# Casting one sixth of the expert weight tiles to bf16 in DRAM during the dense FFN stages, for use in the expert stage

A Trainium2 kernel in raw Bass for eight cores, reviewed for correctness before it was run.

## The reference

~~~python
import math
import jax
import jax.numpy as jnp
from jax import lax
import numpy as np
D_MODEL = 2048
BATCH = 4
SEQ = 2048
DEPTH = 2
CTX_LEN = 256
GRID_W = 64
N_DENSE_LAYERS = (DEPTH + 1) // 2
N_MOE_LAYERS = DEPTH // 2
EPS = 1e-6
POOL_WINDOWS = (2, 4, 8, 16)
POOL_GROUPS = len(POOL_WINDOWS)
POOL_WIDTH = D_MODEL // 2
POOL_GROUP_DIM = POOL_WIDTH // POOL_GROUPS
SGU_WIDTH = D_MODEL // 2
SGU_GROUPS = 8
SGU_GROUP_DIM = SGU_WIDTH // SGU_GROUPS
CHUNK = 128
DIFF_HEADS = D_MODEL // 256
DIFF_QK_DIM = 64
DIFF_V_DIM = 2 * DIFF_QK_DIM
DIFF_WIDTH = DIFF_HEADS * DIFF_V_DIM
ROPE_BASE = 10000.0
Q_BLOCK = 128
N_BRANCHES = 3
OFF_A = 0
OFF_B = OFF_A + POOL_WIDTH
OFF_Q = OFF_B + 2 * SGU_WIDTH
OFF_K = OFF_Q + DIFF_HEADS * 2 * DIFF_QK_DIM
OFF_V = OFF_K + DIFF_HEADS * 2 * DIFF_QK_DIM
OFF_G = OFF_V + DIFF_WIDTH
IN_WIDTH = OFF_G + N_BRANCHES * D_MODEL
D_FF = 5632
N_EXPERTS = 8
TOP_K = 2
D_FF_EXPERT = D_MODEL * 7 // 2
kernel_name = 'hybrid_pool_sgu_diffattn_moe_dit'
def rms_norm(x, g):
    xf = x.astype(jnp.float32)
    y = xf * lax.rsqrt(jnp.mean(xf * xf, axis=-1, keepdims=True) + EPS)
    return (y * g.astype(jnp.float32)).astype(x.dtype)
def layer_norm(x, g):
    xf = x.astype(jnp.float32)
    mu = jnp.mean(xf, axis=-1, keepdims=True)
    var = jnp.mean(jnp.square(xf - mu), axis=-1, keepdims=True)
    return ((xf - mu) * lax.rsqrt(var + EPS) * g.astype(jnp.float32)).astype(x.dtype)
def modulate(h, shift, scale):
    return h * (1 + scale) + shift
def axial_rope_tables(rows):
    half = DIFF_QK_DIM // 2
    inv_freq = jnp.power(ROPE_BASE, -jnp.arange(0, half, 2, dtype=jnp.float32) / half)
    row = jnp.repeat(jnp.arange(rows, dtype=jnp.float32), GRID_W)
    col = jnp.tile(jnp.arange(GRID_W, dtype=jnp.float32), rows)
    ang_r = row[:, None] * inv_freq[None, :]
    ang_c = col[:, None] * inv_freq[None, :]
    ang = jnp.concatenate([ang_r, ang_r, ang_c, ang_c], axis=-1)
    return jnp.cos(ang), jnp.sin(ang)
def rotate_half(y):
    y1, y2 = jnp.split(y, 2, axis=-1)
    return jnp.concatenate([-y2, y1], axis=-1)
def apply_axial_rope(x, cos, sin):
    xr, xc = jnp.split(x, 2, axis=-1)
    rotated = jnp.concatenate([rotate_half(xr), rotate_half(xc)], axis=-1)
    return x * cos.astype(x.dtype) + rotated * sin.astype(x.dtype)
def multiscale_pool(a, w_pool, pool_scale):
    B, S, _ = a.shape
    af = a.astype(jnp.float32)
    cs = jnp.concatenate([jnp.zeros((B, 1, POOL_WIDTH), jnp.float32), jnp.cumsum(af, axis=1)], axis=1)
    t = jnp.arange(S)
    outs = []
    for g, w in enumerate(POOL_WINDOWS):
        lo = jnp.clip(t - w // 2, 0, S)
        hi = jnp.clip(t + w - w // 2, 0, S)
        sl = slice(g * POOL_GROUP_DIM, (g + 1) * POOL_GROUP_DIM)
        csg = cs[..., sl]
        cnt = (hi - lo).astype(jnp.float32)[None, :, None]
        outs.append((csg[:, hi] - csg[:, lo]) / cnt - af[..., sl])
    pooled = jnp.stack(outs, axis=2).astype(a.dtype)
    mixed = jnp.einsum('bsgc,gcd->bsgd', pooled, w_pool)
    return mixed.reshape(B, S, POOL_WIDTH) * pool_scale
def chunk_sgu(z, norm_g, w_s, b_s):
    B, S, _ = z.shape
    z = jax.nn.gelu(z)
    u, v = z[..., :SGU_WIDTH], z[..., SGU_WIDTH:]
    v = layer_norm(v, norm_g)
    v = v.reshape(B, S // CHUNK, CHUNK, SGU_GROUPS, SGU_GROUP_DIM)
    mixed = jnp.einsum('gpq,bnqgc->bnpgc', w_s, v) + b_s.T[None, None, :, :, None]
    return u * mixed.reshape(B, S, SGU_WIDTH)
def qk_heads(cols):
    B, S, _ = cols.shape
    return cols.reshape(B, S, DIFF_HEADS, 2, DIFF_QK_DIM).transpose(3, 0, 2, 1, 4)
def v_heads(cols):
    B, S, _ = cols.shape
    return cols.reshape(B, S, DIFF_HEADS, DIFF_V_DIM).transpose(0, 2, 1, 3)
def diff_attend(q, k, v, lam):
    _, B, H, Sq, dh = q.shape
    nb = Sq // Q_BLOCK
    scale = 1.0 / math.sqrt(DIFF_QK_DIM)
    qb = q.reshape(2, B, H, nb, Q_BLOCK, dh).transpose(3, 0, 1, 2, 4, 5)
    def one_block(qblk):
        s = jnp.einsum('ibhqd,ibhkd->ibhqk', qblk, k).astype(jnp.float32) * scale
        p = jax.nn.softmax(s, axis=-1)
        a = p[0] - lam * p[1]
        return jnp.einsum('bhqk,bhkd->bhqd', a.astype(v.dtype), v)
    o = lax.map(one_block, qb)
    return o.transpose(1, 2, 0, 3, 4).reshape(B, H, Sq, DIFF_V_DIM)
def diff_output(o, subln_g, lambda_init):
    B, H, S, _ = o.shape
    o = rms_norm(o, subln_g) * (1.0 - lambda_init)
    return o.transpose(0, 2, 1, 3).reshape(B, S, DIFF_WIDTH)
def merge_branches(p, a_out, b_out, c_out, w_pa, w_pb, w_pc, w_o):
    g = jax.nn.sigmoid(p[..., OFF_G:])
    ga, gb, gc = g[..., :D_MODEL], g[..., D_MODEL:2 * D_MODEL], g[..., 2 * D_MODEL:]
    merged = ga * (a_out @ w_pa) + gb * (b_out @ w_pb) + gc * (c_out @ w_pc)
    return merged @ w_o
def swiglu(h, w1, w3, w2):
    return (jax.nn.silu(h @ w1) * (h @ w3)) @ w2
def moe_swiglu(h, w_router, w1, w3, w2):
    logits = (h @ w_router).astype(jnp.float32)
    top_vals, top_idx = lax.top_k(logits, TOP_K)
    weights = jax.nn.softmax(top_vals, axis=-1)
    combine = jnp.sum(jax.nn.one_hot(top_idx, N_EXPERTS, dtype=jnp.float32) * weights[..., None], axis=-2)
    out = jnp.zeros_like(h)
    for e in range(N_EXPERTS):
        out = out + combine[..., e:e + 1].astype(h.dtype) * swiglu(h, w1[e], w3[e], w2[e])
    return out
def setup_inputs(seed: int = 0) -> dict:
    key = jax.random.key(seed)
    ks = iter(jax.random.split(key, 40))
    def nrm(shape, scale):
        return jax.random.normal(next(ks), shape, jnp.float32) * scale
    L, D = DEPTH, D_MODEL
    return {
        'x': nrm((BATCH, SEQ, D), 1.0),
        'c': nrm((BATCH, D), 1.0),
        'ctx': nrm((BATCH, CTX_LEN, D), 1.0),
        'c_ctx': nrm((D,), 1.0),
        'w_mod': nrm((L, D, 6 * D), 0.5 * D ** -0.5),
        'b_mod': nrm((L, 6 * D), 0.02),
        'norm1_g': 1.0 + nrm((L, D), 0.1),
        'norm2_g': 1.0 + nrm((L, D), 0.1),
        'w_in': nrm((L, D, IN_WIDTH), D ** -0.5),
        'pool_w': nrm((L, POOL_GROUPS, POOL_GROUP_DIM, POOL_GROUP_DIM), POOL_GROUP_DIM ** -0.5),
        'pool_scale': 1.0 + nrm((L, POOL_WIDTH), 0.1),
        'sgu_norm_g': 1.0 + nrm((L, SGU_WIDTH), 0.1),
        'sgu_w': nrm((L, SGU_GROUPS, CHUNK, CHUNK), CHUNK ** -0.5),
        'sgu_b': 1.0 + nrm((L, SGU_GROUPS, CHUNK), 0.1),
        'lambda_q1': nrm((L, DIFF_QK_DIM), 0.1),
        'lambda_k1': nrm((L, DIFF_QK_DIM), 0.1),
        'lambda_q2': nrm((L, DIFF_QK_DIM), 0.1),
        'lambda_k2': nrm((L, DIFF_QK_DIM), 0.1),
        'attn_subln_g': 1.0 + nrm((L, DIFF_V_DIM), 0.1),
        'w_proj_a': nrm((L, POOL_WIDTH, D), POOL_WIDTH ** -0.5),
        'w_proj_b': nrm((L, SGU_WIDTH, D), SGU_WIDTH ** -0.5),
        'w_proj_c': nrm((L, DIFF_WIDTH, D), DIFF_WIDTH ** -0.5),
        'w_o': nrm((L, D, D), D ** -0.5),
        'ffn_w1': nrm((N_DENSE_LAYERS, D, D_FF), D ** -0.5),
        'ffn_w3': nrm((N_DENSE_LAYERS, D, D_FF), D ** -0.5),
        'ffn_w2': nrm((N_DENSE_LAYERS, D_FF, D), D_FF ** -0.5),
        'moe_router': nrm((N_MOE_LAYERS, D, N_EXPERTS), D ** -0.5),
        'moe_w1': nrm((N_MOE_LAYERS, N_EXPERTS, D, D_FF_EXPERT), D ** -0.5),
        'moe_w3': nrm((N_MOE_LAYERS, N_EXPERTS, D, D_FF_EXPERT), D ** -0.5),
        'moe_w2': nrm((N_MOE_LAYERS, N_EXPERTS, D_FF_EXPERT, D), D_FF_EXPERT ** -0.5),
        'final_norm_g': 1.0 + nrm((D,), 0.1),
    }
def reference(x, c, ctx, c_ctx, w_mod, b_mod, norm1_g, norm2_g, w_in, pool_w, pool_scale,
              sgu_norm_g, sgu_w, sgu_b, lambda_q1, lambda_k1, lambda_q2, lambda_k2, attn_subln_g,
              w_proj_a, w_proj_b, w_proj_c, w_o, ffn_w1, ffn_w3, ffn_w2,
              moe_router, moe_w1, moe_w3, moe_w2, final_norm_g):
    S = x.shape[1]
    ROWS = S // GRID_W
    cos, sin = axial_rope_tables(ROWS)
    for l in range(DEPTH):
        last = l == DEPTH - 1
        lambda_init = 0.8 - 0.6 * math.exp(-0.3 * l)
        mod = jax.nn.silu(c) @ w_mod[l] + b_mod[l]
        sh1, sc1, gt1, sh2, sc2, gt2 = jnp.split(mod[:, None, :], 6, axis=-1)
        mod_c = jax.nn.silu(c_ctx) @ w_mod[l] + b_mod[l]
        csh1, csc1, cgt1, csh2, csc2, cgt2 = jnp.split(mod_c, 6, axis=-1)
        lam = (jnp.exp(jnp.sum(lambda_q1[l] * lambda_k1[l]).astype(jnp.float32))
               - jnp.exp(jnp.sum(lambda_q2[l] * lambda_k2[l]).astype(jnp.float32)) + lambda_init)
        h = modulate(rms_norm(x, norm1_g[l]), sh1, sc1)
        hc = modulate(rms_norm(ctx, norm1_g[l]), csh1, csc1)
        p = h @ w_in[l]
        q = apply_axial_rope(qk_heads(p[..., OFF_Q:OFF_K]), cos, sin)
        k = apply_axial_rope(qk_heads(p[..., OFF_K:OFF_V]), cos, sin)
        v = v_heads(p[..., OFF_V:OFF_G])
        if last:
            pc_kv = hc @ w_in[l][:, OFF_K:OFF_G]
            kc = qk_heads(pc_kv[..., :OFF_V - OFF_K])
            vc = v_heads(pc_kv[..., OFF_V - OFF_K:])
        else:
            pc = hc @ w_in[l]
            kc = qk_heads(pc[..., OFF_K:OFF_V])
            vc = v_heads(pc[..., OFF_V:OFF_G])
        k_all = jnp.concatenate([k, kc], axis=3)
        v_all = jnp.concatenate([v, vc], axis=2)
        c_out = diff_output(diff_attend(q, k_all, v_all, lam), attn_subln_g[l], lambda_init)
        a_out = multiscale_pool(p[..., OFF_A:OFF_B], pool_w[l], pool_scale[l])
        b_out = chunk_sgu(p[..., OFF_B:OFF_Q], sgu_norm_g[l], sgu_w[l], sgu_b[l])
        x = x + gt1 * merge_branches(p, a_out, b_out, c_out, w_proj_a[l], w_proj_b[l], w_proj_c[l], w_o[l])
        if not last:
            qc = qk_heads(pc[..., OFF_Q:OFF_K])
            cc_out = diff_output(diff_attend(qc, kc, vc, lam), attn_subln_g[l], lambda_init)
            ac_out = multiscale_pool(pc[..., OFF_A:OFF_B], pool_w[l], pool_scale[l])
            bc_out = chunk_sgu(pc[..., OFF_B:OFF_Q], sgu_norm_g[l], sgu_w[l], sgu_b[l])
            ctx = ctx + cgt1 * merge_branches(pc, ac_out, bc_out, cc_out,
                                              w_proj_a[l], w_proj_b[l], w_proj_c[l], w_o[l])
        h2 = modulate(rms_norm(x, norm2_g[l]), sh2, sc2)
        if l % 2 == 0:
            e = l // 2
            x = x + gt2 * swiglu(h2, ffn_w1[e], ffn_w3[e], ffn_w2[e])
            if not last:
                hc2 = modulate(rms_norm(ctx, norm2_g[l]), csh2, csc2)
                ctx = ctx + cgt2 * swiglu(hc2, ffn_w1[e], ffn_w3[e], ffn_w2[e])
        else:
            e = l // 2
            x = x + gt2 * moe_swiglu(h2, moe_router[e], moe_w1[e], moe_w3[e], moe_w2[e])
            if not last:
                hc2 = modulate(rms_norm(ctx, norm2_g[l]), csh2, csc2)
                ctx = ctx + cgt2 * moe_swiglu(hc2, moe_router[e], moe_w1[e], moe_w3[e], moe_w2[e])
    return rms_norm(x, final_norm_g)
~~~

## The kernel before

This version passed the check below.

Parts that the change does not touch are left out, as marked.

~~~python
import numpy as np
import concourse.bass as bass
import concourse.mybir as mybir
from concourse.bass_utils import run_bass_kernel_spmd
F32 = mybir.dt.float32
BF16 = mybir.dt.bfloat16
U32 = mybir.dt.uint32
I32 = mybir.dt.int32
AF = mybir.ActivationFunctionType
ALU = mybir.AluOpType
AX = mybir.AxisListType
D = 2048
KC = 16
NH = 8
INW = 12288
EPS = 1e-6
NE = 8
FULL_CFG = dict(SEQ=2048, CTX=256, DFF=5632, DFFE=7168)
ARENA32 = 53200
NR = 8
COLS = {"A": (0, 2), "U": (2, 2), "VS": (4, 2), "Q": (6, 2), "K": (8, 2), "V": (10, 2), "G": (12, 12)}
LAM_INIT = [0.8 - 0.6 * float(np.exp(-0.3 * l)) for l in range(2)]
class Sig:
    def __init__(self, sem):
        self.sem = sem
        self.base = 0
        self.n = 0
    def one(self):
        self.n += 1
        return self.sem, 1
    def dma(self):
        self.n += 16
        return self.sem, 16
    def more(self, v):
        self.n += v
        return self.sem, v
    def at(self, v):
        assert v > 0
        return self.sem, self.base + v
    def landed(self, k):
        return self.at(16 * k)
    def last(self):
# ... lines 43 to 46 left out
class Turn:
    def __init__(self, sem):
        self.sem = sem
    def one(self):
        return self.sem, 1
    def dma(self):
        return self.sem, 16
    def at(self, v):
        assert v > 0
        return self.sem, v
    def taken(self, v):
        return self.sem, -v
class Tile:
    def __init__(self, name, off, pieces):
        self.name, self.off, self.blks = name, off, []
        o = 0
        for n, mc in pieces:
            for a in range(0, n, 512):
                self.blks.append((o + a, min(512, n - a), mc))
            o += n
        self.n = o
        self.cols = slice(off, off + o)
def build(cfg, debug_outs=()):
    SEQ, CTX, DFF, DFFE = cfg["SEQ"], cfg["CTX"], cfg["DFF"], cfg["DFFE"]
    T = SEQ // 2
    NTT = T // 128
    NF = DFFE // 128
    NFD = DFF // 128
    W2F = NFD // 4
    NK = SEQ + CTX
    nc = bass.Bass("TRN2", target_bir_lowering=False)
    def din(name, shape, dt=F32):
        return nc.dram_tensor(name, list(shape), dt, kind="ExternalInput").ap()
    def dscr(name, shape, dt):
        kind = "ExternalOutput" if name in debug_outs else "Internal"
        return nc.dram_tensor(name, list(shape), dt, kind=kind).ap()
    OWN = Tile("own", 0, [(T, 0)])
    CTXT = Tile("ctx", T, [(CTX, 1)])
    OTH = Tile("oth", T + CTX, [(T, 0)])
    MAIN = Tile("main", 0, [(T, 0), (CTX, 1)])
    ALL = Tile("all", 0, [(T, 0), (CTX, 1), (T, 0)])
    xin = din("xT", [D, NK])
    cvec = din("cvec", [128, KC, 2])
    w_mod = din("w_mod", [2, 96, 128, 2048])
    b_mod = din("b_mod", [2, 128, 96])
    n1g = din("n1g", [2, 128, KC])
    n2g = din("n2g", [2, 128, KC])
    w_in = din("w_in", [2, 96, 128, 2048])
    pool_w = din("pool_w", [2, 128, 2048])
    pool_sc = din("pool_sc", [2, 128, 8])
    sgu_ng = din("sgu_ng", [2, 1024])
    sgu_wT = din("sgu_wT", [2, 128, 1024])
    sgu_b = din("sgu_b", [2, 1024])
    lamv = din("lamv", [2, 4, 64])
    subln = din("subln", [2, 128])
    w_pr = din("w_pr", [2, 8, 3, 128, 2048])
    w_o = din("w_o", [2, KC, 128, 2048])
    ffn_w13 = din("ffn_w13", [NFD, 2, 128, 2048])
    ffn_w2 = din("ffn_w2", [KC, 4, 128, W2F * 128])
    router = din("router", [128, KC, NE])
    moe_w = din("moe_w", [NE, 3 * NF, 128, 2048])
    route_c = din("route_c", [128, 8 + 8 + 64 + 8])
    tri = din("tri", [128, 128])
    fngr = din("fngr", [D])
    rope_t = din("rope", [2, 128, 2 * T])
    cmat = din("cmat", [2, 128, 128])
    hmask = din("hmask", [128, 4])
    pedge = din("pedge", [3, 128, 4, 16])
    out_tok = nc.dram_tensor("out_tok", [T, D], F32, kind="ExternalOutput").ap()
    xs = dscr("xs", [D, NK], F32)
    a_s = dscr("a_s", [1024, NK], F32)
    KT = dscr("KT", [NH, 128, NK], BF16)
    VV = dscr("VV", [NK, 1024], BF16)
    u_s = dscr("u_s", [1024, NK], BF16)
    vn_s = dscr("vn_s", [NK, 1024], BF16)
    q_s = dscr("q_s", [1024, NK], BF16)
    g_s = dscr("g_s", [6144, NK], BF16)
    ao_s = dscr("ao_s", [1024, NK], BF16)
    bo_s = dscr("bo_s", [1024, NK], BF16)
    co_s = dscr("co_s", [1024, NK], BF16)
    x_tok = dscr("x_tok", [T, D], F32)
    x_sorted = dscr("x_sorted", [NE * T, D], BF16)
    y_sorted = dscr("y_sorted", [NE * T, D], F32)
    arena_t = nc.alloc_sbuf_tensor("arena", [128, ARENA32], F32)
    psall = nc.alloc_psum_tensor("psall", [128, 8 * 512], F32)
    PS = [psall[:, i * 512:(i + 1) * 512] for i in range(8)]
    sigs = {}
    def sig(name):
        if name not in sigs:
            sigs[name] = Sig(nc.alloc_semaphore(name))
        return sigs[name]
    ring_landed = [Sig(nc.alloc_semaphore("ring_landed%d" % i)) for i in range(NR)]
    ring_free = Sig(nc.alloc_semaphore("ring_free"))
    ring_taken = [0]
    def ring_tiles(n):
        k = ring_taken[0]
        ring_taken[0] += n
        return k
    def arrived(k):
        return ring_landed[k % NR].landed(k // NR + 1)
    def weights(e, k, src):
        if k >= NR:
            e.wait_ge(*ring_free.at(k - NR + 1))
        n = src.shape[-1]
        e.dma_start(out=ring[k % NR][:, 0:n], in_=src).then_inc(ring_landed[k % NR].sem, 16)
    joined = {n: Sig(nc.alloc_semaphore("joined_" + n)) for n in ("tensor", "scalar", "vector", "sync")}
    def stage(pe=None, act=None, dve=None, pool=None, sp=None, join=True):
        for f, on in ((pool, block.gpsimd), (pe, block.tensor), (act, block.scalar), (dve, block.vector), (sp, block.sync)):
            if f:
                on(f)
        for s in sigs.values():
            s.settle()
        if join:
            for name, on in (("tensor", block.tensor), ("scalar", block.scalar), ("vector", block.vector), ("sync", block.sync)):
                def leave(e, name=name):
                    e.drain().then_inc(*joined[name].one())
                on(leave)
            for name, on in (("tensor", block.tensor), ("scalar", block.scalar), ("vector", block.vector), ("sync", block.sync)):
                def enter(e, name=name):
                    for other in joined:
                        if other != name:
                            e.wait_ge(*joined[other].last())
                on(enter)
    class Arena:
        off = 0
        base = 0
        def alloc(self, shape, dt):
            ne = int(np.prod(shape))
            n32 = (ne + 1) // 2 if dt == BF16 else ne
            n32 = (n32 + 7) // 8 * 8
            a = arena_t[:, self.off:self.off + n32]
            self.off += n32
            assert self.off <= ARENA32, ("arena overflow", self.off)
            if dt != F32:
                a = a.bitcast(dt)
            a = a[:, 0:ne]
            if len(shape) == 2:
                a = a.rearrange("p (a b) -> p a b", a=shape[0])
            elif len(shape) == 3:
                a = a.rearrange("p (a b c) -> p a b c", a=shape[0], b=shape[1])
            elif len(shape) == 4:
                a = a.rearrange("p (a b c d) -> p a b c d", a=shape[0], b=shape[1], c=shape[2])
            return a
    A = Arena()
    ones32 = A.alloc([128], F32)
    ident32 = A.alloc([128], F32)
    identbf = A.alloc([128], BF16)
    hmask_t = A.alloc([4], F32)
    modv = A.alloc([2, 2, 6, KC], F32)
    lam_t = A.alloc([2, 2], F32)
    subg_t = A.alloc([2, 128], F32)
# ... lines 198 to 229 left out
    def stage_mod():
# ... lines 231 to 238 left out
        vself, ls_summed, ls_exped = sig("dve_self"), sig("dve_out"), sig("act_out")
        k0 = ring_tiles(32)
        def sp(e):
            e.dma_start(out=cv, in_=cvec).then_inc(*cv_landed.dma())
# ... lines 243 to 248 left out
        def pool(e):
            for i in range(32):
                weights(e, k0 + i, w_mod[0, i])
        def act(e):
            e.wait_ge(*cv_landed.landed(1))
            e.activation(out=sc_t, in_=cv, func=AF.Silu).then_inc(*silu_done.one())
            for l in range(2):
                e.wait_ge(*ls_summed.at(l + 1))
                e.activation(out=ls[:, l], in_=ls[:, l], func=AF.Exp).then_inc(*ls_exped.one())
        def pe(e):
            e.wait_ge(*silu_done.at(1))
            for v in range(2):
                for j in range(16):
                    mod_tile(e, k0 + 16 * v + j, PS[v], j, int(j > 0)).then_inc(*mm_done.one())
                e.drain().then_inc(*ring_free.one())
        def dve(e):
            e.wait_ge(*small_landed.landed(13))
            e.tensor_copy(out=identbf, in_=ident32).then_inc(*vself.one())
            e.memset(eps_t, EPS).then_inc(*vself.one())
# ... lines 268 to 282 left out
    def stage_win(l, src):
        A.off = A.base
        NB, NS, NV = 7, 4, 12
        H = A.alloc([KC, NK], BF16)
        xoff = A.off
        X = [A.alloc([KC, 512], F32) for _ in range(2)]
# ... lines 289 to 307 left out
        NBLK = len(blks)
        own = OWN.blks
        edge = own + [(OTH.off, 8, 0), (OTH.off + T - 8, 8, 0)]
        ranges = {k: blks if l == 0 or k in "KV" else own for k in COLS}
        ranges["A"] = blks if l == 0 else edge
        groups, vblock, held = [], {}, []
        mods, nmod = {}, 0
        k0 = ring_tiles(0)
        for kind in ("V", "A", "K", "Q", "VS", "U", "G"):
            b0, nbb = COLS[kind]
# ... lines 318 to 355 left out
        BT = next(b for b in (6, 5, 4) if ntv % b == 0)
# ... lines 357 to 410 left out
        def pool(e):
            for i, t in enumerate(held):
                weights(e, k0 + i, w_in[l, t] if t >= 0 else w_mod[(31 - t) // 96, (31 - t) % 96])
        def total(e, b):
            o, nb, mc = blks[b]
# ... lines 416 to 456 left out
        def squares(e, b):
            o, nb, mc = blks[b]
            for kc in range(KC):
                i = KC * b + kc
                if kc % 4 == 0:
                    e.wait_ge(*x_landed[b % 2][kc // 4].landed(b // 2 + 1))
                if i >= 2:
                    e.wait_ge(*sq_added.at(i - 1))
# ... lines 465 to 475 left out
        def evict(e, u):
# ... lines 477 to 488 left out
            elif kind == "A":
                k = s32[u]
                if k >= 2:
                    e.wait_ge(*a_sent[k % 2].landed(k // 2))
                e.activation(out=sta[k % 2][:, 0:nb], in_=PS[u % NB][:, 0:nb], func=AF.Copy).then_inc(*evicted.one())
            else:
                k = s16[u]
                if k >= NS:
                    e.wait_ge(*out_sent[k % NS].landed(k // NS))
                w = 512 if kind == "V" else nb
                func = {"U": AF.Gelu, "G": AF.Sigmoid}.get(kind, AF.Copy)
# ... lines 500 to 547 left out
        def rope(e, u):
# ... lines 549 to 560 left out
            if s >= NS:
                e.wait_ge(*out_sent[s % NS].landed(s // NS))
            e.tensor_tensor(out=st16[s % NS][:, 0:nb], in0=a1, in1=a2, op=ALU.add).then_inc(*roped.one())
        def normalise(e, k):
# ... lines 565 to 567 left out
        def finish(e, k):
# ... lines 569 to 572 left out
            if k == 0:
                e.wait_ge(*ngt_landed.landed(1))
            for tt in range(k * BT, (k + 1) * BT):
                v = vg[tt % NV]
                e.tensor_scalar(out=v, in0=v, scalar1=mvv[:, tt, 0:1], scalar2=mvv[:, tt, 3:4], op0=ALU.subtract, op1=ALU.mult).then_inc(*vself.one())
                if tt >= 2:
                    e.wait_ge(*vn_sent[tt % 2].landed(tt // 2))
                e.wait_ge(*vself.last())
                e.tensor_tensor(out=stn[tt % 2], in0=v, in1=ngt, op=ALU.mult).then_inc(*vn_done.one())
        def dve(e):
            add(e, 0)
            for b in range(NBLK):
                if b + 1 < NBLK:
                    add(e, b + 1)
                scale(e, b)
            e.wait_ge(*small_landed.landed(1))
            for u in range(nv0, len(groups)):
                for i, k in mods.get(u, ()):
# ... lines 591 to 608 left out
    def stage_mid(l):
# ... lines 610 to 626 left out
        U = A.alloc([8, qn], BF16)
# ... lines 628 to 630 left out
        P = [A.alloc([2, qn], BF16) for _ in range(4)]
# ... lines 632 to 648 left out
        NS, NI = len(steps), len(items)
# ... lines 650 to 710 left out
        NT = NS + 16
# ... lines 712 to 762 left out
        def sp(e):
# ... lines 764 to 773 left out
            for j in range(NS + 1):
                for h in range(NH):
                    if h >= 1 and h + 1 < NH and j == first[h * len(qblks)] + 2:
                        load_head(e, h + 1)
                    if h < NH - 1 and j == min(NS, drawn[(h + 1) * len(qblks) - 1] + 12):
                        store_head(e, h)
                    if fill and j == first[h * len(qblks)] + 6:
# ... lines 781 to 799 left out
        def scores(e, j):
# ... lines 801 to 803 left out
            if j == first[h * len(qblks)]:
                e.wait_ge(*head_landed[h % 2].landed(3 * (h // 2 + 1)))
            if j >= 2:
                e.wait_ge(*exped.at(j - 1))
# ... lines 808 to 811 left out
        def values(e, j):
# ... lines 813 to 821 left out
            for a in range(na):
                s, q = a // nq, a % nq
                last = c == len(kcs) - 1 and (a % 3 == 2 or a == na - 1)
                m = e.matmul(PS[4 + a // 3][:, a % 3 * 129:a % 3 * 129 + 129], lhsT=e2[j % NE2][:, s, q * 128:(q + 1) * 128],
                             rhs=vb[h % 2][:, kcs[c], 0:129], start=False, stop=last)
            m.then_inc(*av_mm.one())
        def side_pe(e, ev):
# ... lines 829 to 837 left out
            elif ev[0] == "sgu":
                tt, gh = ev[1:]
                if gates[ev] == 0:
                    e.wait_ge(*arrived(k_sgu))
                e.wait_ge(*vn_landed[tt % 3].landed(tt // 3 + 1))
                for gg in range(4):
                    g = gh * 4 + gg
# ... lines 845 to 875 left out
        def act(e):
            roots = {}
            for i in range(NI):
                roots.setdefault(min(drawn[i] + 4, NS - 1), []).append(i)
            for j in range(NS):
                i, c = steps[j]
# ... lines 882 to 912 left out
        def side_dve(e, ev):
            n = nth[ev]
            e.wait_ge(*side_mm.at(n + 1))
            if ev[0] == "turn":
                h, o, nb, kcs = items[ev[1]]
                if o == qblks[0][1] and h >= 2:
                    e.wait_ge(*out_sent[h % 2].landed(h // 2))
                e.tensor_copy(out=cst[h % 2][:, o:o + nb], in_=PS[7].bitcast(BF16)[:, 0:nb]).then_inc(*side_read.one())
                e.wait_ge(*side_read.last())
# ... lines 922 to 929 left out
            else:
                g, dd, bi = ev[1:]
                r, (name, o, nb), k = 2 * g + dd, qblks[bi], st_of[ev]
                if k >= 3:
                    e.wait_ge(*st_sent[k % 3].landed(k // 3))
                e.tensor_scalar(out=st[k % 3][:, 0:nb], in0=PS[7][:, 0:nb], scalar1=psc[:, r:r + 1], scalar2=None, op0=ALU.mult).then_inc(*side_read.one())
                e.wait_ge(*side_read.last())
                e.drain().then_inc(*side_out.one())
        def pool_ops(e):
            for k, (c, t) in enumerate(jobs):
                g, n, a = c // 2, t.n, ab[k % 2]
                L = n + 16
                mi = {"own": 0, "oth": 2}.get(t.name)
                p, p_ = P[g][:, c % 2], t.off
                e.wait_ge(*a_landed[k % 2].landed(3 * (k // 2 + 1)))
                if k >= 1:
                    e.wait_ge(*pooled.at(k))
# ... lines 947 to 984 left out
        def dve(e):
# ... lines 986 to 988 left out
            if fill:
                e.memset(zrow, 0.0).then_inc(*zrow_set.one())
            e.wait_ge(*small_landed.landed(3))
            e.wait_ge(*u_landed.landed(1))
            ops = pool_ops(e)
            for j in range(NT + 1):
# ... lines 995 to 1009 left out
    def x_home(n):
        off = A.off
        A.off = ARENA32 - KC * n
        X = A.alloc([KC, n], F32)
        A.off = off
        return X
    def stage_merge(l, t, src):
# ... lines 1017 to 1019 left out
        X = x_home(n)
        acc = A.alloc([n], F32)
        M = A.alloc([KC, n], BF16)
        NG, NB = 3, 8
# ... lines 1024 to 1029 left out
        BR = [A.alloc([8, n], BF16) for _ in range(3)]
# ... lines 1031 to 1036 left out
        NPG = KC * nbk * 3
        k0 = ring_tiles(24)
        k1 = ring_tiles(KC)
        def pool(e):
            for i in range(24):
                weights(e, k0 + i, w_pr[l, i // 3, i % 3])
            for jj in range(KC):
                weights(e, k1 + jj, w_o[l, jj])
        def sp(e):
            for i, s in enumerate((ao_s, bo_s, co_s)):
# ... lines 1047 to 1057 left out
        def pe(e):
            for i in range(3):
                e.wait_ge(*br_landed[i].landed(1))
            u = 0
            for jp in range(8):
                for xi in range(3):
                    e.wait_ge(*arrived(k0 + 3 * jp + xi))
                for c in range(2):
                    for o, nb, mc in blks:
                        for xi in range(3):
                            w = ring[(k0 + 3 * jp + xi) % NR].rearrange("p (a b) -> p a b", a=8)
                            if u >= NB:
                                e.wait_ge(*gated.at(u - NB + 1))
# ... lines 1071 to 1109 left out
        def dve(e):
            u = k = 0
            for j in range(KC):
                e.wait_ge(*g_landed[j % NG].landed(j // NG + 1))
                g = gb[j % NG]
                for o, nb, mc in blks:
# ... lines 1116 to 1127 left out
                    e.wait_ge(*gated.at(u + 3))
                    e.tensor_tensor(out=M[:, j, o:o + nb], in0=t1, in1=t2, op=ALU.add).then_inc(*merged.one())
                    u += 3
                    k += 1
            v = 0
            for jj in range(KC):
                if jj % 4 == 0:
                    e.wait_ge(*x_landed[jj // 4].landed(1))
                for o, nb, mc in blks:
                    x = X[:, jj, o:o + nb]
                    e.wait_ge(*o_mm.at(v + 1))
                    e.scalar_tensor_tensor(out=x, in0=PS[v % NB][:, 0:nb], scalar=modv[:, l, mc, 2, jj:jj + 1], in1=x, op0=ALU.mult, op1=ALU.add).then_inc(*summed.one())
                    v += 1
                    if v >= 2:
                        add(e, v - 2)
            add(e, v - 1)
        stage(pe, act, dve, pool, sp)
        return x_sent.sem, x_sent.base
    def stage_ffn(l, t, stored):
        A.off = A.base
        n, blks = t.n, t.blks
        nbk = len(blks)
        X = x_home(n)
        acc = A.alloc([n], F32)
        H2 = A.alloc([KC, n], BF16)
        srt = rstd = acc
        NS = 4
        soff = A.off
        s = [A.alloc([512], F32) for _ in range(NS)]
        A.off = soff
        xr = [A.alloc([n], F32) for _ in range(2)]
        A.off = max(A.off, soff + NS * 512)
        G = A.alloc([NFD, n], BF16)
        tmp = s
        sum_mm, rooted, rstd_done, scaled, h_done = sig("sum_mm"), sig("rooted"), sig("rstd_done"), sig("scaled"), sig("h_done")
        h1_mm, h3_mm, silued, g_done, d_mm, summed = sig("mm_done"), sig("h3_mm"), sig("silued"), sig("g_done"), sig("o_mm"), sig("summed")
        x_landed, out_sent = [sig("xr_landed%d" % i) for i in range(2)], [sig("out_sent%d" % i) for i in range(2)]
        fgroups = [range(0, 3)] + [range(f, f + 1) for f in range(3, NFD)]
        units = [(f, bi) for fg in fgroups for bi in range(nbk) for f in fg]
        k0 = ring_tiles(2 * NFD)
        k1 = ring_tiles(4 * KC)
        order = [(kc, bi) for bi in range(nbk) for kc in range(KC)]
        def pool(e):
            for i in range(2 * NFD):
                weights(e, k0 + i, ffn_w13[i // 2, i % 2])
            for i in range(4 * KC):
                weights(e, k1 + i, ffn_w2[i // 4, i % 4])
        def sp(e):
            e.wait_ge(*stored)
            e.wait_ge(*g_done.at(len(units)))
            for jj in range(KC):
                if jj >= 2:
                    e.wait_ge(*out_sent[jj % 2].landed(jj // 2))
                e.dma_start(out=xr[jj % 2], in_=xs[jj * 128:(jj + 1) * 128, t.cols]).then_inc(*x_landed[jj % 2].dma())
                if jj >= 1:
                    store(e, jj - 1)
            store(e, KC - 1)
            for q in out_sent:
                e.wait_ge(*q.last())
        def store(e, jj):
            e.wait_ge(*summed.at((jj + 1) * nbk))
            e.dma_start(out=xs[jj * 128:(jj + 1) * 128, t.cols], in_=xr[jj % 2]).then_inc(*out_sent[jj % 2].dma())
        def pe(e):
            for bi, (o, nb, mc) in enumerate(blks):
                e.matmul(PS[bi][:, 0:nb], lhsT=ones32, rhs=acc[:, o:o + nb], start=True, stop=True).then_inc(*sum_mm.one())
            e.wait_ge(*rooted.at(nbk))
            owed, p = 0, 0
            for fg in fgroups:
                for f in fg:
                    for which in range(2):
                        e.wait_ge(*arrived(k0 + 2 * f + which))
                for bi, (o, nb, mc) in enumerate(blks):
                    for f in fg:
                        if f == 0:
                            e.wait_ge(*h_done.at(KC * (bi + 1)))
                        if p >= 4:
                            e.wait_ge(*g_done.at(p - 3))
                        for which, mm in ((0, h1_mm), (1, h3_mm)):
                            w = ring[(k0 + 2 * f + which) % NR].rearrange("p (a b) -> p a b", a=KC)
                            for kc in range(KC):
                                m = e.matmul(PS[2 * (p % 4) + which][:, 0:nb], lhsT=w[:, kc, :], rhs=H2[:, kc, o:o + nb], start=kc == 0, stop=kc == KC - 1)
                                if kc == 0 and owed:
                                    m.then_inc(*ring_free.more(owed))
                                    owed = 0
                            m.then_inc(*mm.one())
                        p += 1
                owed += 2 * len(fg)
            e.wait_ge(*g_done.at(len(units)))
            v = 0
            for jj in range(KC):
                for q in range(4):
                    e.wait_ge(*arrived(k1 + 4 * jj + q))
                for o, nb, mc in blks:
# ... lines 1221 to 1247 left out
        def dve(e):
# ... lines 1249 to 1266 left out
            for jj in range(KC):
                e.wait_ge(*x_landed[jj % 2].landed(jj // 2 + 1))
                for o, nb, mc in blks:
                    x = xr[jj % 2][:, o:o + nb]
# ... lines 1271 to 1274 left out
    def stage_route(l, t):
# ... lines 1276 to 1278 left out
        X = x_home(n)
# ... lines 1280 to 1348 left out
        def pe(e):
            for bi, (o, nb, mc) in enumerate(blks):
                e.matmul(PS[bi][:, 0:nb], lhsT=ones32, rhs=acc[:, o:o + nb], start=True, stop=True).then_inc(*sum_done.one())
            e.wait_ge(*small_landed.landed(3))
            e.wait_ge(*root_done.at(nbk))
            for kc in range(KC):
# ... lines 1355 to 1379 left out
        def dve(e):
# ... lines 1381 to 1440 left out
            for u in range(4 * ntt):
                tt, q = u // 4, u % 4
                e.wait_ge(*x_tp.at(u + 1))
                if q == 0 and tt >= 2:
                    e.wait_ge(*x_sent[tt % 2].landed(tt // 2))
                e.tensor_copy(out=xrow[tt % 2][:, q * 512:(q + 1) * 512], in_=PS[6 + u % 2]).then_inc(*x_rowed.one())
            e.wait_ge(*vself.last())
        stage(pe, act, dve, pool, sp)
        return rows_sent.sem, rows_sent.base
    def stage_experts(scattered):
        A.off = A.base
        NT = 4
        NW = 3 * NF
        NB = T // 128
        assert NW % NR == 0
        G = A.alloc([NF, T], BF16)
        XT = A.alloc([KC, T], BF16)
        sy = A.alloc([2048], F32)
        xt = [A.alloc([D], BF16) for _ in range(NT)]
        k0 = ring_tiles(NE * NW)
        turns = {}
        def turn(name):
            if name not in turns:
                turns[name] = Turn(nc.alloc_semaphore("turn_" + name))
# ... lines 1465 to 1473 left out
                return ((hi if i >= 4 else lo) >> (i % 4 * 4)) & 15
            word = (lo * (7 - i >> 2) + hi * (i >> 2)).with_bounds(min_val=0, max_val=8 * 4369)
            return (word >> ((i & 3) * 4)) & 15
        words = {}
        def load_words(e):
            words[e] = [e.value_load(nblk_t[0:1, k:k + 1]).with_bounds(min_val=0, max_val=8 * 4369) for k in range(2)]
        def subs(nb):
            if nb <= 4:
                return [(0, 128 * nb)]
            return [(0, 64 * nb), (64 * nb, 64 * nb)]
        def slots(nb):
            return 4 if nb <= 4 else 2
        def h_bank(nb, f, which, s):
            if nb <= 4:
                return PS[2 * (f % 4) + which][:, 0:128 * nb]
            return PS[4 * (f % 2) + 2 * which + s][:, 0:64 * nb]
        def h_span(nb, f, which):
            if nb <= 4:
                return PS[2 * (f % 4) + which][:, 0:128 * nb]
            b = 4 * (f % 2) + 2 * which
            return psall[:, b * 512:(b + 2) * 512].rearrange("p (a b) -> p a b", a=2)[:, :, 0:64 * nb]
        def s_slot(nb, f):
            if nb <= 4:
                return sy[:, (f % 4) * 512:(f % 4) * 512 + 128 * nb]
            return sy[:, (f % 2) * 1024:(f % 2) * 1024 + 128 * nb].rearrange("p (a b) -> p a b", a=2)
        def g_span(nb, f):
            if nb <= 4:
                return G[:, f, 0:128 * nb]
            return G[:, f, 0:128 * nb].rearrange("p (a b) -> p a b", a=2)
        def by_count(e, k, run):
            m = (k + 14) & 15
            for nb in (2, 3):
                with e.If(m == nb - 2):
                    run(nb)
            with e.If(m > 1):
                with e.If(m == 2):
                    run(4)
                with e.If(m > 2):
                    with e.If(m == 15):
                        run(1)
                    with e.If(m < 15):
                        for nb in list(range(5, NB + 1)) + [0]:
                            with e.If(m == (nb + 14) % 16):
                                run(nb)
        def pool(e):
            for x in range(NE):
                for i in range(NW):
                    weights(e, k0 + x * NW + i, moe_w[x, i])
        def load_rows(e, x, b0, b1):
            k = blocks_of(e, x)
            for b in range(b0, b1):
                with e.If(k > b):
                    if b >= NT:
                        e.wait_ge(*rows_free.at(b - NT + 1))
                    e.dma_start(out=xt[b % NT], in_=x_sorted[x * T + b * 128:x * T + (b + 1) * 128, :]).then_inc(*rows_landed[b % NT].dma())
        def rows_done(e, x):
            k = blocks_of(e, x)
            for nb in range(1, NB + 1):
                with e.If(k == nb):
                    e.wait_ge(*rows_free.at(nb))
                    e.sem_inc(*rows_free.taken(nb))
        def sp(e):
            load_words(e)
            e.wait_ge(*scattered)
            load_rows(e, 0, 0, NT)
            for x in range(NE):
                load_rows(e, x, NT, NB)
                for i in range(NW):
                    if i == 2 * NF:
                        rows_done(e, x)
                        if x + 1 < NE:
                            load_rows(e, x + 1, 0, NT)
                    e.wait_ge(*arrived(k0 + x * NW + i))
                    e.sem_inc(*w_ready.one())
        def pe_turn(e, nb):
            for b in range(nb):
                e.wait_ge(*rows_landed[b % NT].at(16 * (b // NT + 1)))
                for half in range(2):
                    u = 2 * b + half
                    if u >= 8:
                        e.wait_ge(*xt_done.at(u - 7))
                    for c in range(8):
                        kc = half * 8 + c
                        m = e.transpose(PS[u % 8].bitcast(BF16)[:, c * 128:(c + 1) * 128], xt[b % NT][:, kc * 128:(kc + 1) * 128], identbf)
                    m.then_inc(*xt_tp.one())
            for i in range(min(nb, NT)):
                e.sem_inc(*rows_landed[i].taken(16 * ((nb - i + NT - 1) // NT)))
            e.wait_ge(*xt_done.at(2 * nb))
            e.sem_inc(*xt_done.taken(2 * nb))
            for f in range(NF):
                if f >= slots(nb):
                    e.wait_ge(*g_done.at(f - slots(nb) + 1))
                for which, mm in ((0, h1_mm), (1, h3_mm)):
                    e.wait_ge(*w_ready.at(2 * f + which + 1))
                    w = ring[(k0 + 2 * f + which) % NR].rearrange("p (kc c) -> p kc c", kc=KC)
                    for kc in range(KC):
                        for s, (o, n) in enumerate(subs(nb)):
                            m = e.matmul(h_bank(nb, f, which, s), lhsT=w[:, kc, :], rhs=XT[:, kc, o:o + n], start=kc == 0, stop=kc == KC - 1)
                            if kc == 0 and s == 0 and (f > 0 or which > 0):
                                m.then_inc(*ring_free.one())
                    m.then_inc(*mm.one())
            e.wait_ge(*g_done.at(NF))
            e.sem_inc(*g_done.taken(NF))
            nq = NF // 4
            for d in range(4):
                for q in range(nq):
                    i = 2 * NF + d * nq + q
                    e.wait_ge(*w_ready.at(i + 1))
                    w = ring[(k0 + i) % NR].rearrange("p (f c) -> p f c", f=4)
                    for b in range(nb):
                        u = d * nb + b
# ... lines 1585 to 1590 left out
                        if q == nq - 1:
                            m.then_inc(*y_mm.one())
            e.sem_inc(*w_ready.taken(NW))
            e.wait_ge(*y_free.at(4 * nb))
            e.sem_inc(*y_free.taken(4 * nb))
            e.sem_inc(*ring_free.one())
        def pe_skip(e):
            for i in range(NW):
                e.wait_ge(*w_ready.at(i + 1))
                e.sem_inc(*ring_free.one())
            e.sem_inc(*w_ready.taken(NW))
        def pe(e):
            load_words(e)
            with e.Fori(0, NE) as x:
                by_count(e, blocks_of(e, x), lambda nb: pe_turn(e, nb) if nb else pe_skip(e))
        def act_turn(e, nb, x):
            for f in range(NF):
                e.wait_ge(*h1_mm.at(f + 1))
                e.activation(out=s_slot(nb, f), in_=h_span(nb, f, 0), func=AF.Silu).then_inc(*silued.one())
            e.sem_inc(*h1_mm.taken(NF))
            for d in range(4):
                for b in range(nb):
# ... lines 1613 to 1622 left out
        def dve_turn(e, nb):
# ... lines 1624 to 1630 left out
            e.sem_inc(*xt_tp.taken(2 * nb))
            for f in range(NF):
                e.wait_ge(*h3_mm.at(f + 1))
                e.wait_ge(*silued.at(f + 1))
                e.tensor_tensor(out=g_span(nb, f), in0=s_slot(nb, f), in1=h_span(nb, f, 1), op=ALU.mult).then_inc(*g_done.one())
            e.sem_inc(*h3_mm.taken(NF))
            e.sem_inc(*silued.taken(NF))
            for u in range(4 * nb):
                e.wait_ge(*y_mm.at(u + 1))
# ... lines 1640 to 1651 left out
    def stage_combine(l, t):
        A.off = A.base
        ntt = t.n // 128
        NY = 3
# ... lines 1656 to 1677 left out
        def sp(e):
            e.dma_start(out=fnb, in_=fngr.partition_broadcast(128)).then_inc(*f_landed.dma())
            for tt in range(ntt):
                if tt >= NY:
                    e.wait_ge(*out_sent[tt % NY].landed(tt // NY))
                e.dma_start(out=xr[tt % NY], in_=x_tok[tt * 128:(tt + 1) * 128, :]).then_inc(*x_landed[tt % NY].dma())
                if tt >= 1:
# ... lines 1685 to 1702 left out
        def dve(e):
# ... lines 1704 to 1709 left out
            for tt in range(ntt + 1):
                if tt < ntt:
                    y, z = y1[tt % NY], y2[tt % NY]
                    e.wait_ge(*y_landed[tt % NY].landed(2 * (tt // NY + 1)))
                    e.tensor_scalar(out=y, in0=y, scalar1=rw_t[:, 0, tt:tt + 1], scalar2=None, op0=ALU.mult).then_inc(*vself.one())
                    e.wait_ge(*vself.last())
# ... lines 1716 to 1718 left out
                    e.wait_ge(*vself.last())
                    e.wait_ge(*x_landed[tt % NY].landed(tt // NY + 1))
                    e.tensor_tensor(out=y, in0=y, in1=xr[tt % NY], op=ALU.add).then_inc(*summed.one())
                if tt >= 1:
# ... lines 1723 to 1726 left out
                    if k == 0:
                        e.wait_ge(*f_landed.landed(1))
                    e.scalar_tensor_tensor(out=xr[k % NY], in0=y1[k % NY], scalar=ss[:, k, 2:3], in1=fnb, op0=ALU.mult, op1=ALU.mult).then_inc(*scaled.one())
        stage(pe, act, dve, pool, sp)
    with nc.Block() as block:
        stage_mod()
        stage_win(0, xin)
        stage_mid(0)
        for t in (MAIN, OTH):
            stored = stage_merge(0, t, xin)
            stage_ffn(0, t, stored)
# ... lines 1738 to 1748 left out
def _consts(cfg, s):
    SEQ, CTX = cfg["SEQ"], cfg["CTX"]
    T = SEQ // 2
# ... lines 1752 to 1775 left out
    def edges(t0, n, Sq):
        e = np.zeros((128, 4, 16), np.float32)
        for g, w in enumerate((2, 4, 8, 16)):
            for idx, t in enumerate(list(range(t0, t0 + 8)) + list(range(t0 + n - 8, t0 + n))):
                lo = min(max(t - w // 2, 0), Sq)
                hi = min(max(t + w - w // 2, 0), Sq)
                e[:, g, idx] = 1.0 / float(hi - lo)
        return e
# ... lines 1784 to 1808 left out
def _route_consts(T):
# ... lines 1810 to 1812 left out
    c[:, 16:80] = np.tile(np.arange(8) * 128, 8)
    c[:, 80:88] = 16.0 ** (np.arange(8) % 4)
    return c
def prep_inputs(inp, cfg):
    T = cfg["SEQ"] // 2
    f32 = lambda a: np.ascontiguousarray(np.asarray(a, dtype=np.float32))
    shared = dict(
# ... lines 1820 to 1830 left out
        router=np.ascontiguousarray(np.transpose(f32(inp["moe_router"])[0].reshape(KC, 128, NE), (1, 0, 2))),
        moe_w=_expert_tiles(np.asarray(inp["moe_w1"])[0], np.asarray(inp["moe_w3"])[0], np.asarray(inp["moe_w2"])[0]),
        route_c=_route_consts(T), tri=np.triu(np.ones((128, 128), np.float32), 1),
    )
# ... lines 1835 to 1845 left out
def assemble(results, cfg):
    SEQ = cfg["SEQ"]
    T = SEQ // 2
# ... lines 1849 to 1860 left out
~~~

## The change

The expert stage streams 168 fp32 weight tiles per expert through the eight-slot ring and is bound by that traffic. The change uses the lighter DMA load of the two dense FFN calls to copy every sixth expert tile from `moe_w` to bf16 DRAM scratch, one tensor `moe_bf` per expert. The copies are issued by GpSimd between its weight loads, with at most four in flight, one per semaphore in `cast_landed`. The expert stage waits for all copies once and then loads those tiles from the scratch at half the read bytes.

~~~diff
--- before.py
+++ after.py
@@ -126,8 +126,10 @@
     co_s = dscr("co_s", [1024, NK], BF16)
     x_tok = dscr("x_tok", [T, D], F32)
     x_sorted = dscr("x_sorted", [NE * T, D], BF16)
     y_sorted = dscr("y_sorted", [NE * T, D], F32)
+    NCX, CASTS = NF // 2, 4
+    moe_bf = [dscr("moe_bf%d" % x, [NCX, 128, 2048], BF16) for x in range(NE)]
     arena_t = nc.alloc_sbuf_tensor("arena", [128, ARENA32], F32)
     psall = nc.alloc_psum_tensor("psall", [128, 8 * 512], F32)
     PS = [psall[:, i * 512:(i + 1) * 512] for i in range(8)]
     sigs = {}
@@ -148,8 +150,16 @@
         if k >= NR:
             e.wait_ge(*ring_free.at(k - NR + 1))
         n = src.shape[-1]
         e.dma_start(out=ring[k % NR][:, 0:n], in_=src).then_inc(ring_landed[k % NR].sem, 16)
+    cast_landed = [Sig(nc.alloc_semaphore("cast_landed%d" % i)) for i in range(CASTS)]
+    cast_next = [0]
+    def casts(e, n):
+        for c in range(cast_next[0], min(cast_next[0] + n, NE * NCX)):
+            if c >= CASTS:
+                e.wait_ge(*cast_landed[c % CASTS].landed(c // CASTS))
+            e.dma_start(out=moe_bf[c // NCX][c % NCX], in_=moe_w[c // NCX, 6 * (c % NCX) + 5]).then_inc(cast_landed[c % CASTS].sem, 16)
+        cast_next[0] = min(cast_next[0] + n, NE * NCX)
     joined = {n: Sig(nc.alloc_semaphore("joined_" + n)) for n in ("tensor", "scalar", "vector", "sync")}
     def stage(pe=None, act=None, dve=None, pool=None, sp=None, join=True):
         for f, on in ((pool, block.gpsimd), (pe, block.tensor), (act, block.scalar), (dve, block.vector), (sp, block.sync)):
             if f:
@@ -1169,10 +1179,16 @@
         order = [(kc, bi) for bi in range(nbk) for kc in range(KC)]
         def pool(e):
             for i in range(2 * NFD):
                 weights(e, k0 + i, ffn_w13[i // 2, i % 2])
+                if t is MAIN and i >= 8 or i % 2 == 1:
+                    casts(e, 1)
             for i in range(4 * KC):
                 weights(e, k1 + i, ffn_w2[i // 4, i % 4])
+                if t is MAIN or i % 2 == 1:
+                    casts(e, 1)
+            if t is OTH:
+                casts(e, NE * NCX)
         def sp(e):
             e.wait_ge(*stored)
             e.wait_ge(*g_done.at(len(units)))
             for jj in range(KC):
@@ -1515,11 +1531,13 @@
                         for nb in list(range(5, NB + 1)) + [0]:
                             with e.If(m == (nb + 14) % 16):
                                 run(nb)
         def pool(e):
+            for c in range(CASTS):
+                e.wait_ge(*cast_landed[c].landed(NE * NCX // CASTS))
             for x in range(NE):
                 for i in range(NW):
-                    weights(e, k0 + x * NW + i, moe_w[x, i])
+                    weights(e, k0 + x * NW + i, moe_bf[x][i // 6] if i % 6 == 5 else moe_w[x, i])
         def load_rows(e, x, b0, b1):
             k = blocks_of(e, x)
             for b in range(b0, b1):
                 with e.If(k > b):
~~~

## The check

The check is the build for the chip, then a run in the instruction-level simulator with its race detector on. The run must end, and the outputs must be finite and agree with the reference within bounds. The ways it can end:

A. it passes
B. a data race: two accesses to the same memory (SBUF, PSUM or DRAM) that nothing orders, a PSUM bank conflict among them
C. a semaphore race: a wait that different increments can meet, or an increment or clear that is not ordered with a wait and can change what the wait sees
D. deadlock or hang: instructions wait on each other for ever, whether the build finds the cycle, the simulator stops, or the run times out
E. NaN or inf turns up in an output or on the way
F. wrong values: finite, but they differ from the reference by more than the check allows
G. a read of memory that was never written or still holds another tile's data, or an access out of bounds
H. the build refuses the kernel: no space, an operand or instruction that the hardware rules do not allow, or a check of the builder such as low-precision accumulation
I. the chip stops the program with an error

## The review, before the run

**Which tiles are cast and read.** With DFFE 7168, `NF` is 56, `NW` is 168 and `NCX` is 28. Cast number c writes `moe_bf[c // NCX][c % NCX]` from `moe_w[c // NCX, 6 * (c % NCX) + 5]`. The reader takes `moe_bf[x][i // 6] if i % 6 == 5`, so i = 6j + 5 reads entry j, written from tile 6j + 5. The last such i is 167, giving j = 27, which is in bounds.

**Every entry is written.** `t is MAIN and i >= 8 or i % 2 == 1` groups as (MAIN and i >= 8) or odd.
- MAIN's first loop has 88 trips: 4 casts below i = 8, then 80, which is 84. The second loop adds 64, making 148.
- OTH adds 44 and 32, which is 76. The total is 224 = `NE * NCX`.
- At other sizes the closing `casts(e, NE * NCX)` under `t is OTH` finishes the list, and the `min` stops it from running over.
- `t` is the `MAIN` or `OTH` object itself, passed by `for t in (MAIN, OTH)`, so the identity tests hold.

**Semaphore counts.** Cast c increments `cast_landed[c % 4]` by 16. Before cast c is issued, `cast_landed[c % CASTS].landed(c // CASTS)` waits for cast c - 4. Each semaphore therefore has one DMA in flight, and no wait can be met by a mix of two transfers. This matters because the Trainium skill's "DMA: Bandwidth & Descriptors" warns that DMAs sharing a semaphore can fill each other's count.

The final wait is `landed(NE * NCX // CASTS)` = `landed(56)` = 896, exactly 56 increments of 16. The division is exact at other sizes: `assert NW % NR == 0` forces `NF` to a multiple of 8. These `Sig` objects are outside `sigs`, so `settle()` never moves their base. That is right, since the counts run across stages, as `ring_landed` already does.

**Ordering of the DRAM data.** GpSimd issues the casts, waits on all four semaphores at the head of `stage_experts`' `pool`, and only then issues the loads that read `moe_bf`. No queue order is relied on. GpSimd is not in `joined`, but writer and reader share its program order and the waits. `moe_w` is only read.

**Ring.** `weights` keeps its `ring_free` wait, slot and increment, and only `src` changes. `src.shape[-1]` is 2048 in both cases. PE, SP and the `w_ready` counts see the same tile sequence.

**Deadlock.** The new waits depend only on casts that GpSimd has already issued, and those transfers wait for no engine. They can delay weight loads but cannot close a cycle with `ring_free`. In the dense stage the first group needs six ring tiles, and eight slots can be filled.

**Dtypes and numerics.** The ring feeds matmuls against bf16 `H2` and `XT`, so the old load already cast fp32 to bf16 by DMA. The new path casts once into DRAM and copies bf16 unchanged, giving the same values. The same skill page allows a cast during DMA only from GpSimd, and the casts are issued from there. Shapes match at [128, 2048].

**Emission state.** `cast_next` advances while `pool` is emitted. `joined[name].one()` likewise changes state inside emitted functions, so a single call in program order is already assumed.

**Space.** The scratch is eight DRAM tensors of 14.7 MB. No SBUF or PSUM allocation changes. Four semaphores are added; the total cannot be counted from the lines shown, but `sig` reuses names between stages.

**Least trusted place.** It is the cast DMA itself, a DRAM-to-DRAM cast that the visible code has not used before. The builder could object to it, or the semaphore budget could be full. Nothing in the code shown points to either.

A 89%, B 2%, C 2%, D 2%, E 0.5%, F 1%, G 1%, H 2%, I 0.5%

Forecast: A

## The result

The version passed the check. It also gave the right result on a Trainium2 chip.

## Which parts matter

Each of these was run through the same check:

- the change without its part at lines 1519 to 1521 (from `for x in range(NE):`) of the kernel before: passed the check

## Why

The change adds one producer, the cast DMAs, and one consumer, the expert weight loads. GpSimd issues both, and several things have to hold.

**Index map.** Cast c writes `moe_bf[c // NCX][c % NCX]` from `moe_w[c // NCX, 6 * (c % NCX) + 5]`. The load takes `moe_bf[x][i // 6] if i % 6 == 5`. For i = 6j + 5 the load reads entry j, which was cast from tile 6j + 5. With `NF` = 56 the last case is i = 167 and j = 27, inside `NCX` = 28. An offset of 4 instead of 5 on one side would put a wrong tile in the ring and give finite, wrong values (not run).

**Ordering through DRAM.** Queue order would not make a load see the cast's bytes. The Trainium skill's "DMA: Bandwidth & Descriptors" says a DMA that reads what an earlier one wrote must be issued after a wait on the earlier one's completion semaphore. `e.wait_ge(*cast_landed[c].landed(NE * NCX // CASTS))` provides that on all four semaphores before the first expert load.

Each semaphore gets 56 increments of 16, and the wait asks for 896. Asking for 55 landings would leave the last cast of each semaphore out of this wait (not run).

Inside `casts`, cast c first waits for cast c - 4, from c = 4 on. Each semaphore therefore has only one transfer in flight, and a count cannot be met by parts of two transfers.

**All 224 casts are issued.** At full size MAIN issues 4 + 80 + 64 = 148 and OTH issues 44 + 32 = 76. At sizes where the loops fall short, `casts(e, NE * NCX)` under `t is OTH` issues the rest. Without that line, such a size would leave the final wait unmet and GpSimd would hang (not run).

The grouping of `t is MAIN and i >= 8 or i % 2 == 1` only affects pacing. Another grouping would move casts to a later point but lose none.

**Deadlock.** A cast wait depends only on a transfer that GpSimd issued earlier in its own code. That transfer needs no ring slot and waits on no semaphore of another engine. The `ring_free` wait in `weights` is unchanged, so the new waits can delay loads but cannot close a cycle.

**Semaphore bookkeeping.** `cast_landed` is built directly and not through `sig`, so `for s in sigs.values(): s.settle()` never touches it. Its counts run across stages, as those of `ring_landed` do.

**Numerics.** The tile is rounded to bf16 once, in the cast, and the later load copies it. The declaration of `ring` is not printed. Its use in matmuls against the bf16 `H2` and `XT` is consistent with loads that already rounded to bf16. The cast during DMA is issued from GpSimd, the queue the same page requires for casts.

**What the runs settle.** The full change passed. The change without its part at lines 1519 to 1521 also passed. There the casts still run but the expert loads take `moe_w` as before. So the cast DMAs in the FFN stages are acceptable by themselves, and both sources of the tiles meet the bounds.

**What they do not settle.** That part spans the place where the new waits were inserted, so it probably dropped the waits together with the swap. No run keeps the swap and removes the waits. The case for them therefore rests on the skill page and the code. Nothing shows whether the change is faster.

## On a chip

The version also gave the right result on a Trainium2 chip, so correctness was seen there too; the number of runs is not given. By the skill page on DMA, completion order between transfers is not fixed on the chip, so correct runs at other timings rest on the waits in the code. The speed of the change is shown by nothing here.

## The review in hindsight

The forecast was right. What decided it was counting the casts against the final wait (148 + 76 = 224, and 56 landings per semaphore), together with tracing i = 6j + 5 to entry j.

The review also saw that writer and reader share GpSimd's program order and that the order comes from the waits: "No queue order is relied on."

The place it trusted least, the DRAM-to-DRAM cast, turned out to be sound. The run without lines 1519 to 1521 still issues those casts and passes. The phrase "giving the same values" goes slightly further than the evidence, because the runs show agreement within the check's bounds and not bitwise equality.

## What to carry to other kernels

When data is staged through DRAM by one DMA and read by another, look for a wait on the first DMA's full completion count before the second is issued, even when one engine issues both. Count the staged transfers over every trip against that final wait, and check that a closing call issues any remainder at sizes where the loops fall short. Give each transfer in flight its own semaphore where a wait may ask for less than the total of those in flight, and trace the write index and the read index through the first and last entries.
